# A change to a kernel

A Trainium2 kernel in Tile for eight cores. Each change is traced through the code before it is run; then its result is given, and at the end why.

## The inputs

From the reference program:

~~~python
D_MODEL = 2048
BATCH = 1
SEQ = 128
DEPTH = 1
DEC_BATCH = 1
DEC_SEQ = 256
PAST_LEN = 128
GRID_W = 64
N_HEADS = D_MODEL // 256
HEAD_DIM = 128
ATT_W = N_HEADS * HEAD_DIM
MAX_KH = 8
KW = 16
QB = 16
KSPAN = QB + KW
N_QBLK = GRID_W // QB
Q_BLOCK = 128
FNET_GROUPS = 4
FNET_GDIM = D_MODEL // 16
FNET_W = FNET_GROUPS * FNET_GDIM
HY_W = D_MODEL // 4
HYENA_ORDER = 2
FILTER_EMB = 33
FILTER_FF = 64
MIN_DECAY = math.log(1e-2) / 1.5
MAX_DECAY = math.log(1e-2) / 0.3
W_MIX = ATT_W + FNET_W + HY_W
OFF_Q = 0
OFF_K = OFF_Q + ATT_W
OFF_V = OFF_K + ATT_W
OFF_GA = OFF_V + ATT_W
OFF_UB = OFF_GA + ATT_W
OFF_GB = OFF_UB + FNET_W
OFF_HC = OFF_GB + FNET_W
OFF_GC = OFF_HC + 3 * HY_W
OFF_MG = OFF_GC + HY_W
N_IN = OFF_MG + 3 * D_MODEL
EPS = 1e-6
NEG = -1e30
kernel_name = 'hybrid_natten_fnet_hyena_dit_step'
_drawn_inputs = setup_float32
def setup_float32(seed: int = 0) -> dict:
    key = jax.random.key(0)
    ks = jax.random.split(key, 24)
    nrm = jax.random.normal
    f32 = jnp.float32
    return {
        'x_prompt': nrm(ks[0], (BATCH, SEQ, D_MODEL), f32),
        'x_sample': nrm(ks[1], (DEC_BATCH, DEC_SEQ, D_MODEL), f32),
        'cache_k': nrm(ks[2], (DEC_BATCH, DEPTH, PAST_LEN, N_HEADS, HEAD_DIM), f32),
        'cache_v': nrm(ks[3], (DEC_BATCH, DEPTH, PAST_LEN, N_HEADS, HEAD_DIM), f32),
        'c': nrm(ks[4], (DEC_BATCH, D_MODEL), f32),
        'c_ctx': nrm(ks[5], (D_MODEL,), f32),
        'norm_g': 1.0 + 0.01 * nrm(ks[6], (DEPTH, D_MODEL), f32),
        'w_ada': nrm(ks[7], (DEPTH, D_MODEL, 3 * D_MODEL), f32) * D_MODEL ** -0.5,
        'b_ada': 0.02 * nrm(ks[8], (DEPTH, 3 * D_MODEL), f32),
        'w_in': nrm(ks[9], (DEPTH, D_MODEL, N_IN), f32) * D_MODEL ** -0.5,
        'q_norm_g': 1.0 + 0.01 * nrm(ks[10], (DEPTH, HEAD_DIM), f32),
        'k_norm_g': 1.0 + 0.01 * nrm(ks[11], (DEPTH, HEAD_DIM), f32),
        'rpb': 0.1 * nrm(ks[12], (DEPTH, N_HEADS, 2 * MAX_KH - 1, 2 * KW - 1), f32),
        'conv_w': nrm(ks[13], (DEPTH, 3, 3 * HY_W), f32) * 3 ** -0.5,
        'conv_b': 0.02 * nrm(ks[14], (DEPTH, 3 * HY_W), f32),
        'f_w1': nrm(ks[15], (DEPTH, FILTER_EMB, FILTER_FF), f32) * FILTER_EMB ** -0.5,
        'f_b1': 0.1 * nrm(ks[16], (DEPTH, FILTER_FF), f32),
        'f_freq': 1.0 + 0.01 * nrm(ks[17], (DEPTH, FILTER_FF), f32),
        'f_w2': nrm(ks[18], (DEPTH, FILTER_FF, FILTER_FF), f32) * FILTER_FF ** -0.5,
        'f_b2': 0.1 * nrm(ks[19], (DEPTH, FILTER_FF), f32),
        'f_w3': nrm(ks[20], (DEPTH, FILTER_FF, HYENA_ORDER * 2 * HY_W), f32) * FILTER_FF ** -0.5,
        'hy_bias': 0.5 * nrm(ks[21], (DEPTH, HYENA_ORDER, HY_W), f32),
        'w_br': nrm(ks[22], (DEPTH, W_MIX, D_MODEL), f32) * ATT_W ** -0.5,
        'w_out': nrm(ks[23], (DEPTH, D_MODEL, D_MODEL), f32) * D_MODEL ** -0.5,
    }
def setup_float32(seed=0):
    import zlib
    import numpy as np
    out = dict(_drawn_inputs(seed))
    spreads = {}
    factors = {'cache_k': 19.197,
     'norm_g': 6.245,
     'b_ada': 2.699,
     'q_norm_g': 64.0,
     'k_norm_g': 27.076,
     'rpb': 52.583,
     'conv_b': 8.0,
     'f_freq': 8.0,
     'cache_v': 8.0}
    for name, (base, spread) in spreads.items():
        noise = np.random.default_rng([zlib.crc32(name.encode()), seed]).standard_normal(out[name].shape)
        drawn = base * np.exp(spread * noise) if base else spread * noise
        out[name] = __import__('jax').numpy.asarray(drawn.astype(out[name].dtype))
    for name, factor in factors.items():
        out[name] = (out[name] * factor).astype(out[name].dtype)
    return out
def setup_inputs():
    return {k: jnp.asarray(v).astype(jnp.bfloat16) for k, v in setup_float32(0).items()}
~~~

## The kernel

This version passes the check below.

~~~python
import math
import numpy as np
import concourse.bass as bass
from concourse import mybir
BF = mybir.dt.bfloat16
F32 = mybir.dt.float32
AF = mybir.ActivationFunctionType
OP = mybir.AluOpType
AX = mybir.AxisListType
G8 = [list(range(8))]
C8 = ("core_a", "core_b", "hbm")
OFF_Q, OFF_K, OFF_V, OFF_GA = 0, 1024, 2048, 3072
OFF_UB, OFF_GB, OFF_HC, OFF_GC, OFF_MG = 4096, 4608, 5120, 6656, 7168
TOK = ((0, 128, 0), (1, 128, 128), (2, 128, 256))
def input_shard_spec():
    return {
        "cache_k": (None, None, None, C8, None),
        "cache_v": (None, None, None, C8, None),
        "rpb": (None, C8, None, None),
        "hy_bias": (None, None, C8),
        "norm_g": (None, C8),
        "w_br": (None, None, C8),
        "w_out": (None, None, C8),
    }
def _mask():
    col = np.arange(64)
    cs = np.clip(col - 8, 0, 48)
    ok = (col[None] >= cs[:, None]) & (col[None] < cs[:, None] + 16)
    return np.where(np.concatenate([ok, ok], 0), 0.0, -1e30)
def _constants():
    a = np.arange(256)
    wk = math.pi * (a + 0.5) / 256
    C = np.cos(np.outer(a, wk))
    S = np.sin(np.outer(a, wk))
    p = np.arange(128)
    wp = math.pi * (p + 0.5) / 128
    Cp = np.cos(np.outer(p, wp))
    Sp = np.sin(np.outer(p, wp))
    def tiles(m):
        return m.reshape(2, 128, 256).transpose(1, 0, 2).reshape(128, 512)
    FC = np.cos(2 * np.pi * np.outer(a, a) / 256)
    FS = -np.sin(2 * np.pi * np.outer(a, a) / 256)
    big = np.concatenate(
        [tiles(C), tiles(S), Cp, Sp, tiles(C.T), tiles(S.T), tiles(FC), tiles(FS), np.eye(128), np.kron(np.eye(2), np.eye(64)[::-1]), _mask()], 1
    )
    cd = np.cos(2 * np.pi * np.outer(p, p) / 128)
    sd = np.sin(2 * np.pi * np.outer(p, p) / 128)
    z = []
    for L in (128, 256):
        t = np.linspace(0.0, 1.0, L, dtype=np.float32)[:, None]
        w = np.float32(2.0 * math.pi / L) * np.arange(L, dtype=np.float32)[:, None]
        f = np.linspace(1e-4, 15, 16, dtype=np.float32)[None]
        z.append(np.concatenate([t, np.cos(w * f), -np.sin(w * f)], -1))
    zT = np.concatenate(z, 0).T.astype(np.float32)
    dl = np.abs(np.linspace(math.log(1e-2) / 1.5, math.log(1e-2) / 0.3, 512, dtype=np.float32))
    tp = np.linspace(0.0, 1.0, 128, dtype=np.float32)
    ts = np.linspace(0.0, 1.0, 256, dtype=np.float32)
    dec = np.exp(-np.concatenate([tp, ts])[:, None] * dl).astype(np.float32)
    return big, np.concatenate([cd, sd], 1), zT, dec
def kernel(tc, ins, outs):
    nc = tc.nc
    import ml_dtypes
    from contextlib import ExitStack
    big, cdsd, zT, dec = _constants()
    bfa = ml_dtypes.bfloat16
    big_d = nc.inline_tensor(np.ascontiguousarray(big.astype(bfa)), name="c_big")
    cd_d = nc.inline_tensor(np.ascontiguousarray(cdsd.astype(bfa)), name="c_cd")
    zT_d = nc.inline_tensor(np.ascontiguousarray(zT), name="c_z")
    dec_d = nc.inline_tensor(np.ascontiguousarray(dec), name="c_dec")
    w_in = ins["w_in"][0]
    w_ada = ins["w_ada"][0].rearrange("(k p) n -> p k n", p=128)
    wr = w_in.rearrange("(k p) n -> p k n", p=128)
    ET = mybir.EngineType
    V, A, P_, TE = nc.vector, nc.scalar, nc.gpsimd, nc.tensor
    es = ExitStack()
    with es:
        W = es.enter_context(tc.sbuf_pool(name="w", bufs=1))
        PS = es.enter_context(tc.psum_pool(name="ps", bufs=8))
        es.enter_context(tc.manual_schedule(engines={ET.PE, ET.DVE, ET.Activation, ET.Pool, ET.SP}))
        def T(shape, dt=BF, name=None, tag=None):
            return W.tile(shape, dt, name=name, tag=tag or name)
        def Q(shape, dt=F32, name=None):
            return PS.tile(shape, dt, tag="ps", name=name)
        cb = T([128, 3648], BF, "cb")
        ident = cb[:, 3328:3456]
        t1 = T([32, 128], BF, "t1")
        t2 = T([8, 128], BF, "t2")
        t3 = T([4, 192], BF, "t3")
        t4 = T([4, 64], BF, "t4")
        zt = T([33, 384], F32, "zt")
        fw1b = T([33, 64], BF, "fw1b")
        fw2b = T([64, 64], BF, "fw2b")
        fw3 = T([64, 4, 64], BF, "fw3")
        dc = T([128, 3, 64], F32, "dc")
        hyb = T([1, 2, 64], BF, "hyb")
        xt = T([128, 3, 2048], BF, "xt")
        xsrc = [ins["x_prompt"][0], ins["x_sample"][0, 0:128], ins["x_sample"][0, 128:256]]
        tone = T([1, 2], F32, "tone")
        V.memset(tone[:], 0.0)
        A.activation(tone[:, 1:2], tone[:, 0:1], AF.Tanh)
        V.memset(t4[:], 0.0)
        nc.scalar.dma_start(out=t1[0:16, :], in_=ins["c"][0].rearrange("(k p) -> k p", p=128))
        nc.scalar.dma_start(out=t1[16:32, :], in_=ins["c_ctx"].rearrange("(k p) -> k p", p=128))
        nc.scalar.dma_start(out=t2[0:2, :], in_=ins["norm_g"][0].rearrange("(k p) -> k p", p=128))
        nc.sync.dma_start(out=cb[:, 3328:3648], in_=big_d[:, 3328:3648])
        for t in range(3):
            nc.sync.dma_start(out=xt[:, t, :], in_=xsrc[t])
        ps = nc.sync.partition_id()
        nc.sync.dma_start(
            out=t2[2:8, :],
            in_=ins["b_ada"][0].rearrange("(t n) -> t n", t=3)[:, bass.ds(ps * 256, 256)].rearrange("t (k p) -> t k p", p=128),
        )
        wada = {}
        for i, nm in ((1, "sc"), (0, "sh")):
            tl = [T([128, 8, 256], BF, "wada_%s%d" % (nm, h)) for h in range(2)]
            wada[nm] = lambda k, c, tl=tl: tl[k // 8][:, k % 8, c]
            for h in range(2):
                nc.sync.dma_start(out=tl[h][:], in_=w_ada[:, 8 * h : 8 * h + 8, bass.ds(ps * 256 + i * 2048, 256)])
        def chunks(name, nch, width, src, tags=None, gate=None):
            kc = 16 // nch
            tl = [T([128, kc, width], BF, "%s_%d" % (name, i), tags[i] if tags else None) for i in range(nch)]
            if gate is not None:
                V.tensor_copy(out=tl[0][0:1, 0, 0:1], in_=gate)
            for i in range(nch):
                for c, n, s in src:
                    nc.sync.dma_start(out=tl[i][:, :, c : c + n], in_=s[:, i * kc : i * kc + kc])
            return lambda k, c: tl[k // kc][:, k % kc, c]
        def col(off, step, n):
            return wr[:, :, bass.ds(ps * step + off, n)]
        wMG = [None] * 3
        wMG[0] = chunks("wMG0", 4, 256, [(0, 256, col(OFF_MG, 256, 256))])
        pp = nc.gpsimd.partition_id()
        mhalf = T([128, 3], F32, "mhalf")
        P_.memset(mhalf[:], -0.5)
        P_.memset(mhalf[:, 2:3], -1.0)
        cw = ins["conv_w"][0].rearrange("j (g n) -> j g n", g=3)
        cbias = ins["conv_b"].rearrange("j (g n) -> j g n", g=3)
        nc.gpsimd.dma_start(out=zt[:], in_=zT_d[:, :])
        nc.gpsimd.dma_start(out=fw1b[:], in_=ins["f_w1"][0])
        for i, nm in ((0, "f_b1"), (1, "f_freq"), (2, "f_b2")):
            nc.gpsimd.dma_start(out=t4[i : i + 1, :], in_=ins[nm][:, :])
        mod = T([128, 8, 2, 4], F32, "mod")
        cc0_ = tc.collective(replica_groups=G8, shared_outs=[mod[:]], sems=1)
        cc0 = cc0_.__enter__()
        ss = T([128, 3, 2], F32, "ss")
        NA = 1792
        junka = T([128, NA], F32, "junka", "wbr")
        junkb = T([128, 2048 - NA], F32, "junkb")
        rx = T([128, 3], F32, "rx")
        xT = T([128, 16, 384], BF, "xT")
        xs = T([128, 3, 256], BF, "xs")
        XN = [None] * 3
        def sq_a(t):
            A.activation(junka[:], xt[:, t, 0:NA], AF.Square, scale=2048.0**-0.5, accum_out=ss[:, t, 0:1])
        def sq_b(t):
            V.scalar_tensor_tensor(junkb[:], xt[:, t, NA:2048], 1.0 / 2048, xt[:, t, NA:2048], OP.mult, OP.mult, accum_out=ss[:, t, 1:2])
        def x_rms(t):
            V.scalar_tensor_tensor(rx[:, t : t + 1], ss[:, t, 0:1], 1e-6, ss[:, t, 1:2], OP.add, OP.add)
            P_.tensor_tensor(rx[:, t : t + 1], rx[:, t : t + 1], mhalf[:, 0:1], OP.pow)
        def x_scale(t):
            XN[t] = T([128, 2048], BF, "XN%d" % t, "kvall" if t % 2 else "tg")
            V.tensor_scalar(XN[t][:], xt[:, t, :], rx[:, t : t + 1], None, OP.mult)
        pts = {}
        def x_trans(t):
            for g in range(4):
                pt = Q([128, 4, 128], BF, "pt")
                for i in range(4):
                    k = g * 4 + i
                    TE.transpose(pt[:, i, :], XN[t][:, k * 128 : k * 128 + 128], ident)
                pts[t, g] = pt
        def x_evac(t):
            for g in range(4):
                dst = xT[:, g * 4 : g * 4 + 4, t * 128 : t * 128 + 128]
                if g != 3:
                    V.tensor_copy(out=dst, in_=pts[t, g][:])
                else:
                    A.copy(dst, pts[t, g][:])
        vec = T([128, 32], F32, "vec")
        th0 = T([128, 32], F32, "th0")
        s2 = T([128, 32], F32, "s2")
        sT = T([128, 16, 4], BF, "sT")
        hi = sT[:, :, 0:2].rearrange("p k v -> p v k")
        lo = sT[:, :, 2:4].rearrange("p k v -> p v k")
        s2v = s2[:].rearrange("p (v k) -> p v k", v=2)
        fw1 = T([33, 64], F32, "fw1")
        fw2 = T([64, 64], F32, "fw2")
        tp1 = Q([128, 32], BF, "tp1")
        TE.transpose(tp1[:], t1[:], ident[0:32, 0:32])
        sq_a(0)
        sq_b(0)
        V.tensor_copy(out=vec[:], in_=tp1[:])
        x_rms(0)
        nc.gpsimd.dma_start(out=t3[0:3, :].rearrange("j (g n) -> j g n", g=3), in_=cw[:, :, bass.ds(pp * 64, 64)])
        nc.gpsimd.dma_start(out=t3[3:4, :].rearrange("j (g n) -> j g n", g=3), in_=cbias[:, :, bass.ds(pp * 64, 64)])
        sq_a(1)
        sq_b(1)
        x_scale(0)
        A.activation(th0[:], vec[:], AF.Tanh, scale=0.5)
        x_rms(1)
        nc.gpsimd.dma_start(out=fw2b[:], in_=ins["f_w2"][0])
        nc.gpsimd.dma_start(out=fw3[:], in_=ins["f_w3"][0].rearrange("k (a n) -> k a n", a=4)[:, :, bass.ds(pp * 64, 64)])
        x_trans(0)
        V.scalar_tensor_tensor(s2[:], th0[:], 1.0, vec[:], OP.add, OP.mult)
        V.tensor_copy(out=hi, in_=s2v)
        V.tensor_tensor(lo, s2v, hi, OP.subtract)
        sq_a(2)
        sq_b(2)
        x_scale(1)
        A.copy(fw1[:], fw1b[:])
        x_evac(0)
        x_rms(2)
        nc.gpsimd.dma_start(out=dc[:], in_=dec_d[:, :].rearrange("(t p) n -> p t n", p=128)[:, :, bass.ds(pp * 64, 64)])
        nc.gpsimd.dma_start(out=hyb[:], in_=ins["hy_bias"][:, :, :])
        x_trans(1)
        x_scale(2)
        zero8 = T([128, 8], BF, "zero8")
        V.memset(zero8[:], 0.0)
        def ada(nm, dst):
            TE.matmul(dst[:].rearrange("p j v -> p (j v)"), wada[nm](0, slice(0, 128)), zero8[:], start=True, stop=False)
            for h in range(2):
                for j in range(2):
                    for k in range(8 * h, 8 * h + 8):
                        TE.matmul(dst[:, j, :], wada[nm](k, slice(j * 128, j * 128 + 128)), sT[:, k, :], start=False, stop=(j == 1 and k == 15))
        tp4 = Q([64, 4], BF, "tp4")
        TE.transpose(tp4[:], t4[:], ident[0:4, 0:4])
        tp2 = Q([128, 8], BF, "tp2")
        TE.transpose(tp2[:], t2[:], ident[0:8, 0:8])
        p1 = Q([64, 384], F32, "p1")
        TE.matmul(p1[:], fw1[:], zt[:], start=True, stop=True)
        v4 = T([64, 4], F32, "v4")
        V.tensor_copy(out=v4[:], in_=tp4[:])
        frq = T([64, 1], F32, "frq")
        V.tensor_scalar(frq[:], v4[:, 1:2], 1.0 / (2 * math.pi), None, OP.mult)
        v2 = T([128, 8], F32, "v2")
        V.tensor_copy(out=v2[:], in_=tp2[:])
        bsc1 = T([128, 2], F32, "bsc1")
        V.tensor_scalar(bsc1[:], v2[:, 4:6], 1.0, None, OP.add)
        x_evac(1)
        x_trans(2)
        MAGIC = 12582912.0
        def sin_layer(psum, bcol, out):
            a = T([64, 384], F32, "sa")
            V.tensor_scalar(a[:], psum, v4[:, bcol : bcol + 1], frq[:], OP.add, OP.mult)
            r = T([64, 384], F32, "sr")
            V.tensor_scalar(r[:], a[:], MAGIC, MAGIC, OP.add, OP.subtract)
            V.tensor_tensor(a[:], a[:], r[:], OP.subtract)
            A.activation(out, a[:], AF.Sin, scale=6.2831850)
        h1 = T([64, 384], F32, "h1")
        sin_layer(p1[:], 0, h1[:])
        snd = T([128, 2, 4], F32, "snd")
        a2 = T([128, 2, 2], F32, "a2")
        two = lambda ap: ap.unsqueeze(2).broadcast_to([128, 2, 2])
        ada1 = Q([128, 2, 4], F32, "ada1")
        ada("sc", ada1)
        V.scalar_tensor_tensor(a2[:], ada1[:, :, 0:2], 0.5, two(bsc1[:]), OP.mult, OP.add)
        V.scalar_tensor_tensor(a2[:], ada1[:, :, 2:4], 0.5, a2[:], OP.mult, OP.add)
        V.tensor_tensor(snd[:, :, 0:2], a2[:], two(v2[:, 0:2]), OP.mult)
        ada2 = Q([128, 2, 4], F32, "ada2")
        ada("sh", ada2)
        V.scalar_tensor_tensor(a2[:], ada2[:, :, 0:2], 0.5, two(v2[:, 2:4]), OP.mult, OP.add)
        V.scalar_tensor_tensor(snd[:, :, 2:4], ada2[:, :, 2:4], 0.5, a2[:], OP.mult, OP.add)
        n0 = cc0.remote_dma_broadcast_einops(
            mod[:].rearrange("p r j v -> p r (j v)"), snd[:].rearrange("p j v -> p (j v)"), remote_sem=cc0.sems[0], repeat="R p f -> S p R f"
        )
        cc0.wait_inc(cc0.sems[0], n0, acquire=[mod[:]])
        cc0_.__exit__(None, None, None)
        for t in range(3):
            P_.tensor_copy(out=xs[:, t, :], in_=xt[:, t, bass.ds(pp * 256, 256)])
        x_evac(2)
        A.copy(fw2[:], fw2b[:])
        tp3 = Q([128, 2, 4], BF, "tp3")
        TE.transpose(tp3[:, 0, :], t3[:, 0:128], ident[0:4, 0:4])
        TE.transpose(tp3[64:128, 1, :], t3[:, 128:192], ident[0:4, 0:4])
        v3 = T([128, 2, 4], F32, "v3")
        V.tensor_copy(out=v3[:, 0, :], in_=tp3[:, 0, :])
        V.tensor_copy(out=v3[64:128, 1, :], in_=tp3[64:128, 1, :])
        p2 = Q([64, 384], F32, "p2")
        TE.matmul(p2[:], fw2[:], h1[:], start=True, stop=True)
        wA = chunks("wA", 2, 128, [(0, 64, col(OFF_HC, 64, 64)), (64, 64, col(OFF_HC + 512, 64, 64))], gate=snd[0:1, 0, 2:3])
        nc.sync.dma_start(out=cb[:, 0:1280], in_=big_d[:, 0:1280])
        gq = T([128, 2, 128], BF, "gq")
        nc.sync.dma_start(out=gq[:, 0, :], in_=ins["q_norm_g"][0:1, :].broadcast_to([128, 128]))
        nc.sync.dma_start(out=gq[:, 1, :], in_=ins["k_norm_g"][0:1, :].broadcast_to([128, 128]))
        cdt = T([128, 2, 64], BF, "cdt")
        nc.sync.dma_start(
            out=cdt[:], in_=cd_d[:, :].rearrange("p (a n) -> p a n", a=2)[:, :, bass.ds((ps % 2) * 64, 64)]
        )
        ckv = T([128, 2, 128], BF, "ckv")
        bw = T([128, 219], BF, "bw")
        nc.sync.dma_start(out=ckv[:, 0, :], in_=ins["cache_k"][0, 0, :, 0, :])
        rp = ins["rpb"][:, :, :, :]
        for hf_, base in ((0, 5 * 31 + 15 - 63), (1, 4 * 31 + 15 - 63)):
            nc.sync.dma_start(out=bw[hf_ * 64 : hf_ * 64 + 64, :], in_=bass.AP(rp.tensor, base, [[1, 64], [1, 219]]))
        wqkv = chunks("wqkv", 4, 384, [(128 * i, 128, col(1024 * i, 128, 128)) for i in range(3)])
        nc.sync.dma_start(out=cb[:, 1280:3328], in_=big_d[:, 1280:3328])
        nc.sync.dma_start(out=ckv[:, 1, :], in_=ins["cache_v"][0, 0, :, 0, :])
        wB = chunks("wB", 2, 128, [(0, 64, col(OFF_GB, 64, 64)), (64, 64, col(OFF_HC + 1024, 64, 64))])
        wU = chunks("wU", 2, 128, [(0, 128, wr[:, :, bass.ds((ps // 2) * 128 + OFF_UB, 128)])])
        wC = chunks("wC", 1, 64, [(0, 64, col(OFF_GC, 64, 64))])
        wGA = chunks("wGA", 2, 128, [(0, 128, col(OFF_GA, 128, 128))])
        wMG[1] = chunks("wMG1", 4, 256, [(0, 256, col(OFF_MG + 2048, 256, 256))])
        hTk = [T([128, 384], BF, "hT%d" % k) for k in range(16)]
        for k in range(16):
            m = mod[:, k // 2, k % 2, :]
            if k % 8 in (1, 4, 6):
                A.activation(hTk[k][:, 128:384], xT[:, k, 128:384], AF.Identity, scale=m[:, 0:1], bias=m[:, 2:3])
                A.activation(hTk[k][:, 0:128], xT[:, k, 0:128], AF.Identity, scale=m[:, 1:2], bias=m[:, 3:4])
            else:
                V.tensor_scalar(hTk[k][:, 128:384], xT[:, k, 128:384], m[:, 0:1], m[:, 2:3], OP.mult, OP.add)
                V.tensor_scalar(hTk[k][:, 0:128], xT[:, k, 0:128], m[:, 1:2], m[:, 3:4], OP.mult, OP.add)
        h2 = T([64, 384], BF, "h2")
        sin_layer(p2[:], 2, h2[:])
        ones = T([128, 128], BF, "ones")
        P_.memset(ones[:], 1.0)
        onesf = T([128, 128], F32, "onesf")
        P_.memset(onesf[:], 1.0)
        identf = T([128, 128], F32, "identf")
        P_.tensor_copy(out=identf[:], in_=ident)
        kvall = T([128, 2, 8, 128], BF, "kvall")
        yall = T([128, 8, 2, 384], BF, "yall")
        mall = T([128, 2, 8, 384], BF, "mall", "xt")
        oall = T([128, 3, 8, 256], BF, "oall", "xT")
        cc = es.enter_context(
            tc.collective(replica_groups=G8, shared_outs=[kvall[:], yall[:], mall[:], oall[:]], sems=7)
        )
        def bcast(i, dst, src, pat="R p f -> S p R f"):
            n = cc.remote_dma_broadcast_einops(dst, src, remote_sem=cc.sems[i], repeat=pat)
            cc.wait_inc(cc.sems[i], n, acquire=[dst])
        def mmk(out, w, c0, n, ks=range(16)):
            for k in ks:
                TE.matmul(out, w(k, slice(c0, c0 + n)), hTk[k][:], start=(k == 0), stop=(k == 15))
        tg = T([128, 2, 3, 384], BF, "tg")
        pm = [Q([128, 384], F32, "pm") for j in range(2)]
        for k in range(16):
            for j in range(2):
                mmk(pm[j][:], wMG[0], j * 128, 128, [k])
        for j in range(2):
            A.activation(tg[:, j, 0, :], pm[j][:], AF.Tanh, scale=0.5)
        def conv(src, w, dst, lo_, hi_):
            A.activation(dst[lo_:hi_, :], src[lo_:hi_, :], AF.Identity, scale=w[lo_:hi_, 1:2], bias=w[lo_:hi_, 3:4])
            for s, e in ((0, 128), (128, 384)):
                V.scalar_tensor_tensor(dst[lo_:hi_, s + 1 : e], src[lo_:hi_, s : e - 1], w[lo_:hi_, 0:1], dst[lo_:hi_, s + 1 : e], OP.mult, OP.add)
                V.scalar_tensor_tensor(dst[lo_:hi_, s : e - 1], src[lo_:hi_, s + 1 : e], w[lo_:hi_, 2:3], dst[lo_:hi_, s : e - 1], OP.mult, OP.add)
        pA = Q([128, 384], F32, "pA")
        mmk(pA[:], wA, 0, 128, range(0, 6))
        hf = T([128, 3, 4, 64], F32, "hf")
        ha = T([128, 3, 256], BF, "ha")
        for t in range(3):
            p3 = Q([128, 4, 64], F32, "p3")
            TE.matmul(p3[:].rearrange("p a n -> p (a n)"), h2[:, t * 128 : t * 128 + 128], fw3[:].rearrange("k a n -> k (a n)"), start=True, stop=True)
            V.tensor_tensor(hf[:, t], p3[:], dc[:, t, :].unsqueeze(1).broadcast_to([128, 4, 64]), OP.mult)
            A.activation(ha[:, t, :], hf[:, t].rearrange("p a n -> p (a n)"), AF.Abs)
        mmk(pA[:], wA, 0, 128, range(6, 16))
        pn = Q([128, 2, 2], F32, "pn")
        for h in range(2):
            hc = slice(h * 128, h * 128 + 128)
            TE.matmul(pn[:, 0, h : h + 1], ha[:, 0, hc], ones[:, 0:1], start=True, stop=True)
            TE.matmul(pn[:, 1, h : h + 1], ha[:, 1, hc], ones[:, 0:1], start=True, stop=False)
            TE.matmul(pn[:, 1, h : h + 1], ha[:, 2, hc], ones[:, 0:1], start=False, stop=True)
        rn = T([128, 2, 2], F32, "rn")
        V.tensor_scalar(rn[:], pn[:], 1e-6, None, OP.add)
        V.reciprocal(rn[:], rn[:])
        prn = Q([128, 2, 256], F32, "prn")
        dgn = {}
        for l in range(2):
            for h in range(2):
                dgn[l, h] = T([128, 128], F32, "dg%d%d" % (l, h))
                V.tensor_scalar(dgn[l, h][:], identf[:], rn[:, l, h : h + 1], None, OP.mult)
        cA = T([128, 384], F32, "cA")
        conv(pA, v3[:, 0, :], cA, 0, 128)
        vb = T([64, 384], BF, "vb")
        A.copy(vb[:], cA[0:64, :])
        pck = Q([128, 128], BF, "pck")
        TE.transpose(pck[:], ckv[:, 0, :], ident)
        kT = T([128, 512], BF, "kT")
        A.copy(kT[:, 384:512], pck[:])
        bias = T([128, 2, 4, 64], F32, "bias")
        pbw = Q([128, 219], F32, "pbw")
        TE.matmul(pbw[:], cb[:, 3456:3584], bw[:], start=True, stop=True)
        cbs = lambda base, t: cb[:, base + t * 256 : base + t * 256 + 256]
        KF = T([128, 3, 2, 2, 64], F32, "KF")
        def filt(f):
            pk = Q([128, 2, 2, 64], F32, "pk")
            for q in range(2):
                if f == 0:
                    TE.matmul(pk[:, :, q, :], cb[:, 1024 + 128 * q : 1152 + 128 * q], kin[:, 0, :, q, :], start=True, stop=True)
                else:
                    for t in range(2):
                        TE.matmul(pk[:, :, q, :], cbs(512 * q, t)[:, (f - 1) * 128 : f * 128], kin[:, 1 + t, :, q, :], start=(t == 0), stop=(t == 1))
            A.activation(KF[:, f].rearrange("p a b n -> p (a b n)"), pk[:].rearrange("p a b n -> p (a b n)"), AF.Copy, scale=1.0 / (128 if f == 0 else 256))
        ym = T([128, 2, 384], BF, "ym")
        zk = T([128, 3, 64], BF, "zk")
        z1 = T([128, 384], BF, "z1")
        Pz = T([128, 3, 2, 64], BF, "Pz")
        def hy_tok(o):
            src = vb[:] if o == 0 else z1[64:128, :]
            lo_ = 0 if o == 0 else 64
            pz = Q([128, 3, 64], BF, "pz")
            for t in range(3):
                TE.transpose(pz[:, t, :], src[:, t * 128 : t * 128 + 128], ident[lo_ : lo_ + 64, lo_ : lo_ + 64])
            A.copy(zk[:], pz[:])
        def hy_mul(o):
            pZ = Q([128, 3, 2, 64], F32, "pZ")
            for q in range(2):
                TE.matmul(pZ[:, 0, q, :], cb[:, 1024 + 128 * q : 1152 + 128 * q], zk[:, 0, :], start=True, stop=True)
                for f in range(2):
                    for t in range(2):
                        TE.matmul(pZ[:, 1 + f, q, :], cbs(512 * q, t)[:, f * 128 : f * 128 + 128], zk[:, 1 + t, :], start=(t == 0), stop=(t == 1))
            m1 = T([128, 3, 2, 64], F32, "m1")
            m2 = T([128, 3, 2, 64], F32, "m2")
            V.tensor_tensor(m1[:], pZ[:], KF[:, :, o, 0, :].unsqueeze(2).broadcast_to([128, 3, 2, 64]), OP.mult)
            V.tensor_tensor(m2[:], pZ[:], KF[:, :, o, 1, :].unsqueeze(2).broadcast_to([128, 3, 2, 64]), OP.mult)
            V.tensor_tensor(Pz[:, :, 0, :], m1[:, :, 0, :], m2[:, :, 1, :], OP.subtract)
            V.tensor_tensor(Pz[:, :, 1, :], m1[:, :, 1, :], m2[:, :, 0, :], OP.add)
        def hy_inv(o):
            py = Q([128, 384], F32, "py")
            for q in range(2):
                ct0 = cbs(1280 + 512 * q, 0)
                ev = ct0.rearrange("p (t two) -> p t two", two=2)[:, :, 0]
                TE.matmul(py[64:128, 0:128], Pz[:, 0, q, :], ev, start=(q == 0), stop=(q == 1))
            for q in range(2):
                for f in range(2):
                    TE.matmul(py[64:128, 128:384], Pz[:, 1 + f, q, :], cbs(1280 + 512 * q, f), start=(q == 0 and f == 0), stop=(q == 1 and f == 1))
            return py
        pq = [Q([128, 384], F32, "pq%d" % t) for t in range(3)]
        def qkv_k(ks, ts=range(3)):
            for k in ks:
                for t in ts:
                    TE.matmul(pq[t][:], hTk[k][:, t * 128 : t * 128 + 128], wqkv(k, slice(0, 384)), start=(k == 0), stop=(k == 15))
        qkv_k(range(0, 3))
        for l in range(2):
            for h in range(2):
                TE.matmul(prn[:, l, h * 128 : h * 128 + 128], onesf[:], dgn[l, h][:], start=True, stop=True)
        kin = T([128, 3, 2, 2, 64], BF, "kin")
        for t in range(3):
            hft = hf[:, t].rearrange("p a n -> p (a n)")
            V.tensor_tensor(hft, hft, prn[:, min(t, 1), :], OP.mult)
            v = hf[:, t].rearrange("p (o d) n -> p o d n", o=2)
            V.tensor_tensor(kin[:, t, :, 0, :], v[:, :, 0, :], v[:, :, 1, :], OP.add)
            V.tensor_tensor(kin[:, t, :, 1, :], v[:, :, 0, :], v[:, :, 1, :], OP.subtract)
            if t < 2:
                V.tensor_tensor(kin[0:1, t, :, 0, :], v[0:1, :, 0, :], hyb[:], OP.add)
        hy_tok(0)
        qkv_k(range(3, 6))
        for f in range(3):
            filt(f)
        for i in range(2):
            o = 62 - 62 * i
            bv4 = bass.AP(pbw[:].tensor, pbw[:].offset + o, [list(pbw[:].ap[0]), [31, 4], [1, 64]])
            V.tensor_tensor(bias[:, i], bv4, cb[:, 3584:3648].unsqueeze(1).broadcast_to([128, 4, 64]), OP.add)
        qkv_k(range(6, 9))
        hy_mul(0)
        qkv_k(range(9, 12))
        py = hy_inv(0)
        V.tensor_tensor(z1[64:128, :], py[64:128, :], cA[64:128, :], OP.mult)
        qkvb = T([128, 3, 3, 128], BF, "qkvb")
        qT = T([128, 384], BF, "qT")
        sq = T([128, 128], F32, "sq")
        ssq = T([128, 3, 2], F32, "ssq")
        for t in range(3):
            qkv_k(range(12, 16), [t])
            for j in range(2):
                A.activation(sq[:], pq[t][:, j * 128 : j * 128 + 128], AF.Square, accum_out=ssq[:, t, j : j + 1])
            V.tensor_scalar(ssq[:, t], ssq[:, t], 1.0 / 128, 1e-6, OP.mult, OP.add)
            P_.tensor_tensor(ssq[:, t], ssq[:, t], mhalf[:, 0:2], OP.pow)
        for t in range(3):
            for j in range(2):
                V.scalar_tensor_tensor(
                    qkvb[:, t, j, :], pq[t][:, j * 128 : j * 128 + 128], ssq[:, t, j : j + 1], gq[:, j, :], OP.mult, OP.mult
                )
            A.copy(qkvb[:, t, 2, :], pq[t][:, 256:384])
        bcast(0, kvall[:], qkvb[:, 0, 1:3, :], "R p a f -> S p a R f")
        pB = Q([128, 384], F32, "pB")
        mmk(pB[:], wB, 0, 128, range(0, 8))
        hy_tok(1)
        mmk(pB[:], wB, 0, 128, range(8, 16))
        hy_mul(1)
        for t in range(3):
            pt2 = Q([128, 2, 128], BF, "pt2")
            TE.transpose(pt2[:, 0, :], qkvb[:, t, 0, :], ident)
            TE.transpose(pt2[:, 1, :], qkvb[:, t, 1, :], ident)
            V.tensor_copy(out=qT[:, t * 128 : t * 128 + 128], in_=pt2[:, 0, :])
            A.copy(kT[:, t * 128 : t * 128 + 128], pt2[:, 1, :])
        pU = Q([128, 384], F32, "pU")
        mmk(pU[:], wU, 0, 128)
        uT = T([128, 384], BF, "uT")
        A.copy(uT[:], pU[:])
        SC = 128**-0.5
        Pbs = []
        pSs = []
        for t in range(3):
            nk = 128 if t == 0 else 384
            pS = Q([128, 384], F32, "pS")
            TE.matmul(pS[:, 0:nk], qT[:, t * 128 : t * 128 + 128], kT[:, 0:128] if t == 0 else kT[:, 128:512], start=True, stop=True)
            pSs.append(pS)
        Ss, mxs, Es, sms = [], [], [], []
        for t in (1, 2, 0):
            nk = 128 if t == 0 else 384
            S = T([128, 384], F32, "S%d" % t)
            pS = pSs[t]
            if t == 0:
                A.mul(S[:, 0:128], pS[:, 0:128], SC)
            else:
                V.scalar_tensor_tensor(S[:, 0:256], pS[:, 0:256], SC, bias[:, t - 1].rearrange("p a n -> p (a n)"), OP.mult, OP.add)
                A.mul(S[:, 256:384], pS[:, 256:384], SC)
            mx = T([128, 1], F32, "mx%d" % t)
            V.tensor_reduce(mx[:], S[:, 0:nk], AX.X, OP.max, negate=True)
            E_ = S
            sme = T([128, 1], F32, "sme%d" % t)
            A.activation(E_[:, 0:nk], S[:, 0:nk], AF.Exp, bias=mx[:], accum_out=sme[:])
            Es.append((t, nk, E_, sme))
        Pb = [None] * 3
        for t, nk, E_, sme in Es:
            V.reciprocal(sme[:], sme[:])
            Pb[t] = T([128, 384], BF, "Pb%d" % t)
            V.tensor_scalar(Pb[t][:, 0:nk], E_[:, 0:nk], sme[:], None, OP.mult)
        cB = T([128, 384], F32, "cB")
        conv(pB, v3[:, 1, :], cB, 64, 128)
        thb = T([64, 384], F32, "thb")
        A.activation(thb[:], pB[0:64, :], AF.Tanh, scale=0.5)
        sgb = T([64, 384], F32, "sgb")
        V.scalar_tensor_tensor(sgb[:], thb[:], 1.0, pB[0:64, :], OP.add, OP.mult)
        pC = Q([128, 384], F32, "pC")
        mmk(pC[64:128, :], wC, 0, 64)
        thc = T([128, 384], F32, "thc")
        A.activation(thc[64:128, :], pC[64:128, :], AF.Tanh, scale=0.5)
        sgc = T([128, 384], F32, "sgc")
        V.scalar_tensor_tensor(sgc[64:128, :], thc[64:128, :], 1.0, pC[64:128, :], OP.add, OP.mult)
        py = hy_inv(1)
        pF = Q([128, 3, 128], F32, "pF")
        for t in range(3):
            TE.matmul(pF[:, t, :], uT[:, t * 128 : t * 128 + 128], cdt[:].rearrange("p a n -> p (a n)"), start=True, stop=True)
        fab = T([128, 3, 128], BF, "fab")
        A.activation(fab[:, 0, :], pF[:, 0, :], AF.Copy, scale=1.0 / 128)
        A.activation(fab[:, 1:3, :], pF[:, 1:3, :], AF.Copy, scale=1.0 / math.sqrt(256 * 128))
        z2 = T([128, 384], F32, "z2")
        V.tensor_tensor(z2[64:128, :], py[64:128, :], cB[64:128, :], OP.mult)
        V.scalar_tensor_tensor(ym[64:128, 1, :], z2[64:128, :], 0.5, sgc[64:128, :], OP.mult, OP.mult)
        pGA = Q([128, 384], F32, "pGA")
        mmk(pGA[:], wGA, 0, 128, range(0, 8))
        PT = T([128, 3, 256], BF, "PT")
        PTp = T([128, 128], BF, "PTp")
        for t in (1, 2, 0):
            nk = 128 if t == 0 else 384
            ptp = Q([128, 3, 128], BF, "ptp")
            for i in range(nk // 128):
                TE.transpose(ptp[:, i, :], Pb[t][:, i * 128 : i * 128 + 128], ident)
            if t == 0:
                V.tensor_copy(out=PTp[:], in_=ptp[:, 0, :])
            elif t == 1:
                V.tensor_copy(out=PT[:, :, (t - 1) * 128 : t * 128], in_=ptp[:])
            else:
                A.copy(PT[:, :, (t - 1) * 128 : t * 128], ptp[:])
        mmk(pGA[:], wGA, 0, 128, range(8, 16))
        pY = Q([128, 384], F32, "pY")
        for q in range(2):
            ev = cbs(2304 + 512 * q, 0).rearrange("p (t two) -> p t two", two=2)[:, :, 0]
            TE.matmul(pY[0:64, 0:128], fab[:, 0, q * 64 : q * 64 + 64], ev, start=(q == 0), stop=(q == 1))
        for q in range(2):
            for t in range(2):
                TE.matmul(pY[0:64, 128:384], fab[:, 1 + t, q * 64 : q * 64 + 64], cbs(2304 + 512 * q, t), start=(q == 0 and t == 0), stop=(q == 1 and t == 1))
        pO = Q([128, 384], F32, "pO")
        TE.matmul(pO[:, 0:128], qkvb[:, 0, 2, :], PTp[:], start=True, stop=True)
        for i in range(3):
            vv = qkvb[:, 1 + i, 2, :] if i < 2 else ckv[:, 1, :]
            TE.matmul(pO[:, 128:384], vv, PT[:, i, :], start=(i == 0), stop=(i == 2))
        tha = T([128, 384], F32, "tha")
        A.activation(tha[:], pGA[:], AF.Tanh, scale=0.5)
        V.scalar_tensor_tensor(ym[0:64, 1, :], pY[0:64, :], 0.5, sgb[:], OP.mult, OP.mult)
        sga = T([128, 384], F32, "sga")
        V.scalar_tensor_tensor(sga[:], tha[:], 1.0, pGA[:], OP.add, OP.mult)
        V.scalar_tensor_tensor(ym[:, 0, :], pO[:], 0.5, sga[:], OP.mult, OP.mult)
        bcast(1, yall[:].rearrange("p r a t -> p r (a t)"), ym[:].rearrange("p a t -> p (a t)"))
        wMG[2] = chunks("wMG2", 4, 256, [(0, 256, col(OFF_MG + 4096, 256, 256))], ["wMG0_%d" % i for i in range(4)])
        wbr = T([128, 8, 2, 256], BF, "wbr")
        br = ins["w_br"][0]
        nc.sync.dma_start(out=wbr[0:64, :, 1, :], in_=br[1024:1536].rearrange("(r p) n -> p r n", p=64))
        nc.sync.dma_start(out=wbr[64:128, :, 1, :], in_=br[1536:2048].rearrange("(r p) n -> p r n", p=64))
        tl_g = [T([128, 8, 256], BF, "wada_g%d" % h, "wada_sc%d" % h) for h in range(2)]
        wada["g"] = lambda k, c: tl_g[k // 8][:, k % 8, c]
        for h in range(2):
            nc.sync.dma_start(out=tl_g[h][:], in_=w_ada[:, 8 * h : 8 * h + 8, bass.ds(ps * 256 + 4096, 256)])
        nc.sync.dma_start(out=wbr[:, :, 0, :], in_=br[0:1024].rearrange("(r p) n -> p r n", p=128))
        tl_o = [T([128, 8, 256], BF, "wo%d" % h, "wada_sh%d" % h) for h in range(2)]
        wo_src = ins["w_out"][0].rearrange("(r j p) n -> p j r n", p=128, j=2)
        for h in range(2):
            nc.sync.dma_start(out=tl_o[h][:], in_=wo_src[:, h])
        nc.sync.dma_start(out=outs[2][0, 0].rearrange("p h d -> p (h d)"), in_=kvall[:, 0].rearrange("p h d -> p (h d)"))
        nc.sync.dma_start(out=outs[3][0, 0].rearrange("p h d -> p (h d)"), in_=kvall[:, 1].rearrange("p h d -> p (h d)"))
        for i in (1, 2):
            for j in range(2):
                pm_ = Q([128, 384], F32, "pm")
                mmk(pm_[:], wMG[i], j * 128, 128)
                A.activation(tg[:, j, i, :], pm_[:], AF.Tanh, scale=0.5)
                if i == 2 and j == 0:
                    pg = Q([128, 2, 4], F32, "pg")
                    ada("g", pg)
                    ge = T([128, 2, 4], F32, "ge")
                    V.tensor_copy(out=ge[:], in_=pg[:])
                    gc_ = T([128, 2, 2], F32, "gc_")
                    V.tensor_tensor(gc_[:], ge[:, :, 0:2], ge[:, :, 2:4], OP.add)
                    gcol = T([128, 2, 2], F32, "gcol")
                    bh = T([128, 2], F32, "bh")
                    V.tensor_scalar(bh[:], v2[:, 6:8], 0.5, None, OP.mult)
                    dgs = []
                    for jj in range(2):
                        V.tensor_scalar(gcol[:, jj, :], gc_[:, jj, :], 0.25, bh[:, jj : jj + 1], OP.mult, OP.add)
                    for v in range(2):
                        for jj in range(2):
                            dg = T([128, 128], F32, "dg%d%d" % (v, jj))
                            V.tensor_scalar(dg[:], identf[:], gcol[:, jj, v : v + 1], None, OP.mult)
                            dgs.append((v, jj, dg))
        gbc = T([128, 2, 256], F32, "gbc")
        pgb = Q([128, 2, 256], F32, "pgb")
        for v, jj, dg in dgs:
            TE.matmul(pgb[:, v, jj * 128 : jj * 128 + 128], onesf[:], dg[:], start=True, stop=True)
        A.copy(gbc[:].rearrange("p v n -> p (v n)"), pgb[:].rearrange("p v n -> p (v n)"))
        mg = T([128, 2, 384], BF, "mg")
        for j in range(2):
            b3 = [Q([128, 384], F32, "b%d" % i) for i in range(3)]
            cs_ = slice(j * 128, j * 128 + 128)
            for r in range(8):
                TE.matmul(b3[1][:], wbr[0:64, r, 1, cs_], yall[0:64, r, 1, :], start=(r == 0), stop=(r == 7))
                TE.matmul(b3[2][:], wbr[64:128, r, 1, cs_], yall[64:128, r, 1, :], start=(r == 0), stop=(r == 7))
            for r in range(8):
                TE.matmul(b3[0][:], wbr[:, r, 0, cs_], yall[:, r, 0, :], start=(r == 0), stop=(r == 7))
            g3 = [T([128, 384], F32, "g3%d" % i, "cA" if i == 0 else "cB" if i == 1 else "thc") for i in range(3)]
            for i in (1, 2):
                V.scalar_tensor_tensor(g3[i][:], tg[:, j, i, :], 1.0, b3[i][:], OP.add, OP.mult)
            V.tensor_tensor(g3[1][:], g3[1][:], g3[2][:], OP.add)
            V.scalar_tensor_tensor(g3[0][:], tg[:, j, 0, :], 1.0, b3[0][:], OP.add, OP.mult)
            V.tensor_tensor(mg[:, j, :], g3[0][:], g3[1][:], OP.add)
            bcast(2 + j, mall[:, j], mg[:, j, :])
        ob = T([128, 3, 256], BF, "ob")
        po = [Q([128, 256], F32, "po%d" % t) for t in range(3)]
        for j in range(2):
            for t in range(3):
                for r in range(8):
                    TE.matmul(po[t][:], mall[:, j, r, t * 128 : t * 128 + 128], tl_o[j][:, r, :], start=(j == 0 and r == 0), stop=(j == 1 and r == 7))
                if j == 1:
                    of = T([128, 256], F32, "of%d" % t)
                    V.tensor_tensor(of[:], po[t][:], gbc[:, 1 if t == 0 else 0, :], OP.mult)
                    V.tensor_tensor(ob[:, t, :], of[:], xs[:, t, :], OP.add)
                    bcast(4 + t, oall[:, t], ob[:, t, :])
                    dst = outs[0][0] if t == 0 else outs[1][0, (t - 1) * 128 : t * 128]
                    nc.sync.dma_start(out=dst, in_=oall[:, t].rearrange("p r n -> p (r n)"))
~~~

## The check

Each version is built for the chip and then run in the instruction-level simulator with its race detector on. The run must end, and the outputs must be finite and agree with the reference within bounds. A version can fail by a data race, a semaphore race, a deadlock, NaN or inf, wrong values, a read of memory that it has not written, or a refusal by the build. The simulator fills memory that was never written with NaN and refuses most reads of bytes that still belong to an earlier tile. Tile gives a tile its slot at its first write; tiles of one tag take their slots in the order in which the code first writes them, while other ready work may be reordered; a deadlock over slots is found when the kernel is built.

## Change 1, to the kernel above

~~~diff
--- before.py
+++ after.py
@@ -1,7 +1,8 @@
 import math
 import numpy as np
 import concourse.bass as bass
-from concourse import mybir
+from concourse import libnrt, mybir
+from concourse.kernels.custom_comms.operand import DstId, remote_transfer
 BF = mybir.dt.bfloat16
 F32 = mybir.dt.float32
 AF = mybir.ActivationFunctionType
@@ -641,6 +642,30 @@
                     of = T([128, 256], F32, "of%d" % t)
                     V.tensor_tensor(of[:], po[t][:], gbc[:, 1 if t == 0 else 0, :], OP.mult)
                     V.tensor_tensor(ob[:, t, :], of[:], xs[:, t, :], OP.add)
-                    bcast(4 + t, oall[:, t], ob[:, t, :])
-                    dst = outs[0][0] if t == 0 else outs[1][0, (t - 1) * 128 : t * 128]
-                    nc.sync.dma_start(out=dst, in_=oall[:, t].rearrange("p r n -> p (r n)"))
+        NODE = libnrt.TRN2_NUM_CORES_PER_NODE
+        for arm in tc.SwitchCoreId([ET.Pool], n=4 * NODE):
+            rank = arm.logical % 8
+            par = arm.node_id_4 & 1
+            phys = lambda lg: libnrt.logical_to_physical_core_id(lg, par, trn_type="TRN2")
+            to = phys(arm.logical - rank)
+            pa = libnrt.PhysicalAddress.from_phys(to)
+            for t in range(3):
+                mask = libnrt.get_dma_mask_from_physical(arm.pa.phys, to)
+                cc.remote_dma_fused(
+                    [
+                        remote_transfer(
+                            dst_ids=[DstId(rid=pa.rid, pnc=pa.pnc)],
+                            dma_engine_mask=mask,
+                            remote_sem=cc.sems[4 + t].sem,
+                            src=ob[:, t, :],
+                            dst=oall[:, t, rank, :],
+                        )
+                    ]
+                )
+            for t in range(3):
+                got = sum(bin(libnrt.get_dma_mask_from_physical(phys(arm.logical + r), to)).count("1") for r in range(8)) if rank == 0 else 0
+                if got:
+                    cc.wait_inc(cc.sems[4 + t], got, acquire=[oall[:, t]])
+        for t in range(3):
+            dst = outs[0][0] if t == 0 else outs[1][0, (t - 1) * 128 : t * 128]
+            nc.sync.dma_start(out=dst, in_=oall[:, t].rearrange("p r n -> p (r n)"))
~~~

### Trace

1. The diff, hunk by hunk.
- Imports: `from concourse import libnrt, mybir` and `DstId, remote_transfer`. No buffer is touched.
- Removed, inside the `j == 1` loop: `bcast(4 + t, oall[:, t], ob[:, t, :])`, three broadcasts with three waits on `cc.sems[4]`, `[5]` and `[6]`, and the output DMA that followed each.
- Added: `tc.SwitchCoreId([ET.Pool], n=4 * NODE)`, one arm per logical core. Each arm sends `ob[:, t, :]` to `oall[:, t, rank, :]` on the one core `to`, for t = 0, 1, 2.
- Added: a `wait_inc` on `cc.sems[4 + t]`, under `if got`.
- Added after the switch: three `nc.sync.dma_start(out=dst, in_=oall[:, t]...)`, outside any arm.

2. New names and shapes. `oall` is `[128, 3, 8, 256]` BF, so `oall[:, t, rank, :]` is `[128, 256]`. `ob[:, t, :]` is `[128, 256]` BF. The two sides agree, and rank runs 0..7 inside a dim of 8. The per-partition run is 512 bytes. Both sides are SBUF, legal for a DMA. No PSUM operand is added. The signatures of `remote_transfer`, `remote_dma_fused` and `SwitchCoreId` are not printed, so their acceptance cannot be read off here.

3. The old loop, for comparison. `bcast` called `cc.remote_dma_broadcast_einops(dst, src, remote_sem=cc.sems[i], repeat="R p f -> S p R f")`, so each of 8 cores put its 256 columns in slot R of every core's `oall[:, t]`. After `cc.wait_inc(cc.sems[i], n, acquire=[dst])` every core held all 8 slots of 256 = 2048 columns. The output DMA on each core then read a fully written row.

4. The new sends by hand. Logical core 0: `rank = 0`, `to = phys(0)`. It writes `oall[:, t, 0, :]` on core 0 for three t. Logical core 3: `rank = 3`, `arm.logical - rank = 0`, so `to = phys(0)`; it writes `oall[:, t, 3, :]` on core 0. Logical core 7: `rank = 7`, `to = phys(0)`; it writes slot 7 on core 0. All 24 transfers land on core 0. Cores 1..7 receive none. Slots on core 0 are disjoint, so no two sends overlap.

5. Is the wait count on core 0 sufficient? `got` sums, for r = 0..7, the bits of `get_dma_mask_from_physical(phys(arm.logical + r), to)`. The sender with rank r passes `get_dma_mask_from_physical(arm.pa.phys, to)` as `dma_engine_mask`. The same pair gives the same mask provided `arm.pa.phys` equals `phys(arm.logical)`. The count is then one increment per engine of the eight masks. The Trainium skill's DMA page says each participating engine's last descriptor is a strongly ordered +1 that lands after that engine's data, with the remaining increments to 16 written early only for ordinary local HWDGE copies. Whether the remote form increments per mask bit lies in code that is left out; the author's sum matches that reading. Each t has its own semaphore, so one t's arrivals cannot fill another's count.

6. Could a semaphore hang on cores 1..7? There `rank == 0` is false, `got = 0`, `if got:` skips the wait. No increments come to `cc.sems[4..6]` of those cores either. Nothing waits, so these cores proceed.

7. Source side. `ob[:, t, :]` is written by `V.tensor_tensor(ob[:, t, :], of[:], xs[:, t, :], OP.add)` before the switch; the DMA reads it as an operand of a traced call, so Tile adds the VectorE edge. `ob` has its own tag and is not rewritten. That part is ordered.

8. Destination readiness. `oall` has tag `xT`. On core 0 the remote writes must not land before its own reads of `xT` by `A.activation(hTk[k]...)` and `V.tensor_scalar(hTk[k]...)` end. `oall` stays in `shared_outs` of `cc`, whose entry is unchanged. In addition a peer's `ob` depends on `mall`, to which core 0 contributes only after its `hTk` reads. That chain closes the question on core 0.

9. Now the reads after the switch. `nc.sync.dma_start(out=dst, in_=oall[:, t].rearrange("p r n -> p (r n)"))` carries no test of rank; all eight cores issue it three times. On core 0 the Pool arm's `wait_inc(..., acquire=[oall[:, t]])` precedes it, and all 2048 columns are present. On core 1, who wrote `oall[:, 0, 0:8, :]`? By step 4, nobody: core 1's own send went to core 0 as well, not even its own slot 1 is local. No memset of `oall` exists, and `oall` appears elsewhere only in `shared_outs`.

10. What do those bytes hold on cores 1..7? The slot of tag `xT` is 16 * 384 * 2 = 12288 bytes per partition, and `oall` is 3 * 8 * 256 * 2 = 12288 bytes: exactly the same span. So the DMA reads bytes last written as `xT`, the transposed normalised input, by `x_evac`. These bytes belong to an earlier tile, which the simulator refuses to have read. Were the claim of `oall` to reset them, they would be unwritten and thus NaN.

11. Might the cores beyond the first be excused? `outs[0]` and `outs[1]` are addressed in full on every core, with no sharding of outputs printed. How the harness gathers outputs is not printed. Even if only core 0's copy were compared, the reads on cores 1..7 are still executed and fall under the rule on reads.

12. The other outputs. `outs[2]` and `outs[3]` read `kvall`, still broadcast to all by `bcast(0, ...)`. `yall` and `mall` are unchanged. Moving the output DMAs behind the switch only delays them on the SP queue.

13. Pool neighbours: before the switch Pool has, among other work, the earlier broadcasts and the `xs` copies; these are consumed or ordered by operand. SBUF use does not grow.

14. Weighing. The sends and counts on core 0 look consistent. The certain fault on any schedule is that seven cores store `oall` without any write to it after `xT`. The forecast is a refused read of stale or unwritten bytes at the output DMA on a core of nonzero rank. Less likely are wrong values there, should the stale bytes be let through, a build refusal in the unseen calls, or a pass if those cores were neither tracked nor compared.

Verdict before the run: it reads memory that it has not written, or goes out of bounds (chance of passing: 24 in 100).

### Result

The version read memory that it had not written, or went out of bounds.

~~~text
concourse.bass_interp.WorkerFailure: Worker process crashed during simulation: 2 (exit code 1), 3 (exit code 1), 4 (exit code 1), 5 (exit code 1), 6 (exit code 1), 7 (exit code 1), 8 (exit code 1)
Worker 2 raised RuntimeError: Attempt to read data for sbuf tensor oall_510 (id: 101) accessed memory that's potentially conflicting with
- xT_162 (line 82, id: 33)
(The other workers' errors are in this exception's `raised`, and on stderr.)
~~~

## Trying a fix

Steps 9 and 10 found this fault: `oall_510` is `oall`, `xT_162` the earlier tile whose 12288 bytes it shares. Crashed workers 2 to 8 likely are ranks 1 to 7, which receive nothing. In this fix the store runs only where `got` is nonzero, so it belongs in that Pool arm.

~~~diff
--- before.py
+++ after.py
@@ -667,5 +667,4 @@
                 if got:
                     cc.wait_inc(cc.sems[4 + t], got, acquire=[oall[:, t]])
-        for t in range(3):
-            dst = outs[0][0] if t == 0 else outs[1][0, (t - 1) * 128 : t * 128]
-            nc.sync.dma_start(out=dst, in_=oall[:, t].rearrange("p r n -> p (r n)"))
+                    dst = outs[0][0] if t == 0 else outs[1][0, (t - 1) * 128 : t * 128]
+                    nc.gpsimd.dma_start(out=dst, in_=oall[:, t].rearrange("p r n -> p (r n)"))
~~~

Only rank 0 now reads `oall`, and each read inside the arm waits for that arm's count on `cc.sems[4 + t]`. All three sends are issued before any store, and SBUF use is unchanged. Ranks 1 to 7 leave `outs[0]` and `outs[1]` unwritten, which fails if the check compares every core; that is the main risk. A lesser one is a refusal of the DMA inside a Pool arm or a wrong remote count. Chance of passing: 70 in 100.

The patched version passed the check.

The pass confirms that the stores of `oall` on ranks 1 to 7 were the fault, and the patch cures it: only rank 0 reads `oall`, behind its arm's counts. It shows too that unwritten `outs[0]` and `outs[1]` on those ranks are accepted, so they are likely not compared. The change now fills these outputs on rank 0 alone, with the stores on the Pool queue; it was not run on a chip.

## Why change 1 failed

The rule, from the check's text: the simulator refuses most reads of bytes that still belong to an earlier tile. In the kernel before the change, `bcast(4 + t, oall[:, t], ob[:, t, :])` wrote all eight slots on every core, and `acquire=[dst]` held the output DMA for them. On a chip the failing version's DMA would likely just copy finite old `xT` values on ranks 1 to 7.

The trace in hindsight. Steps 4, 9 and 10 decided it. Step 6, "Nothing waits", is false: an output DMA after the join waits for the largest count over the arms, and the join pads ranks 1 to 7 up to it, so there is still no hang. Step 5, "written early only for ordinary local HWDGE copies", is false: the DMA page of the Trainium skill states it for HWDGE without "ordinary local". Its count rested on left-out lines. The runs settle that the unseen calls build. The patched version passed with `outs[0]` and `outs[1]` unwritten on ranks 1 to 7, which bears on the doubt of step 11.

To carry over. When a broadcast to all cores becomes a send to one core, check that every later read of the destination is limited to that core, or that on each other core those bytes are written under that tile, by the core itself or by a peer's send, before the read, above all where the tile reuses an earlier tile's tag.
